# A change to a kernel

A Trainium2 kernel in raw Bass. Each change is traced through the code before it is run; then its result is given, and at the end why.

## The inputs

From the reference program:

~~~python
D_MODEL = 1024
BATCH = 1
SEQ = 256
DEPTH = 1
N_META = 16
BLOCK = 128
PREFIX = BLOCK
N_PAD = PREFIX - N_META
ATT_HEADS = 16
ATT_KV_HEADS = 2
ATT_GROUP = ATT_HEADS // ATT_KV_HEADS
ATT_HEAD_DIM = 64
WINDOW = 128
RET_HEADS = 4
RET_KEY_DIM = 128
RET_VALUE_DIM = 256
ATT_Q_W = ATT_HEADS * ATT_HEAD_DIM
ATT_KV_W = ATT_KV_HEADS * ATT_HEAD_DIM
RET_QK_W = RET_HEADS * RET_KEY_DIM
RET_V_W = RET_HEADS * RET_VALUE_DIM
GATE_W = 2 * D_MODEL
SPLIT_POINTS = (ATT_Q_W,
                ATT_Q_W + ATT_KV_W,
                ATT_Q_W + 2 * ATT_KV_W,
                ATT_Q_W + 2 * ATT_KV_W + RET_QK_W,
                ATT_Q_W + 2 * ATT_KV_W + 2 * RET_QK_W,
                ATT_Q_W + 2 * ATT_KV_W + 2 * RET_QK_W + RET_V_W,
                ATT_Q_W + 2 * ATT_KV_W + 2 * RET_QK_W + 2 * RET_V_W)
IN_WIDTH = ATT_Q_W + 2 * ATT_KV_W + 2 * RET_QK_W + 2 * RET_V_W + GATE_W
N_EXPERTS = 32
TOP_K = 4
D_FF = 1024
SWIGLU_ALPHA = 1.702
SWIGLU_LIMIT = 7.0
EPS = 1e-5
def setup_inputs(seed: int = 0) -> dict:
    key = jax.random.key(seed)
    ks = jax.random.split(key, 20)
    f32 = jnp.float32
    nrm = lambda k, s, sc: jax.random.normal(k, s, f32) * sc
    return {
        "x": nrm(ks[0], (BATCH, SEQ, D_MODEL), 1.0),
        "meta_tokens": nrm(ks[1], (N_META, D_MODEL), 1.0),
        "mix_norm_gain": 1.0 + nrm(ks[2], (DEPTH, D_MODEL), 0.02),
        "w_in": nrm(ks[3], (DEPTH, D_MODEL, IN_WIDTH), D_MODEL ** -0.5),
        "q_norm_gain": 1.0 + nrm(ks[4], (DEPTH, ATT_HEAD_DIM), 0.02),
        "k_norm_gain": 1.0 + nrm(ks[5], (DEPTH, ATT_HEAD_DIM), 0.02),
        "attn_sinks": nrm(ks[6], (DEPTH, ATT_HEADS), 0.5),
        "w_attn_branch": nrm(ks[7], (DEPTH, ATT_Q_W, D_MODEL), ATT_Q_W ** -0.5),
        "w_ret_branch": nrm(ks[8], (DEPTH, RET_V_W, D_MODEL), RET_V_W ** -0.5),
        "w_out": nrm(ks[9], (DEPTH, D_MODEL, D_MODEL), D_MODEL ** -0.5),
        "ffn_norm_gain": 1.0 + nrm(ks[10], (DEPTH, D_MODEL), 0.02),
        "w_router": nrm(ks[11], (DEPTH, D_MODEL, N_EXPERTS), D_MODEL ** -0.5),
        "b_router": nrm(ks[12], (DEPTH, N_EXPERTS), 0.01),
        "w_gate_up": nrm(ks[13], (DEPTH, N_EXPERTS, D_MODEL, 2 * D_FF), D_MODEL ** -0.5),
        "b_gate_up": nrm(ks[14], (DEPTH, N_EXPERTS, 2 * D_FF), 0.01),
        "w_down": nrm(ks[15], (DEPTH, N_EXPERTS, D_FF, D_MODEL), D_FF ** -0.5),
        "b_down": nrm(ks[16], (DEPTH, N_EXPERTS, D_MODEL), 0.01),
    }
def setup_inputs(seed=0):
    import zlib
    import numpy as np
    out = dict(_drawn_inputs(seed))
    spreads = {}
    factors = {'q_norm_gain': 6.981,
     'k_norm_gain': 4.021,
     'b_router': 3.115,
     'b_gate_up': 8.0,
     'b_down': 8.0}
    for name, (base, spread) in spreads.items():
        noise = np.random.default_rng([zlib.crc32(name.encode()), seed]).standard_normal(out[name].shape)
        drawn = base * np.exp(spread * noise) if base else spread * noise
        out[name] = __import__('jax').numpy.asarray(drawn.astype(out[name].dtype))
    for name, factor in factors.items():
        out[name] = (out[name] * factor).astype(out[name].dtype)
    return out
~~~

## The kernel

This version passes the check below. Parts that the changes do not touch are left out, as marked.

~~~python
from contextlib import ExitStack
import numpy as np
import concourse.bass as bass
from concourse import mybir
F32 = mybir.dt.float32
I32 = mybir.dt.int32
U32 = mybir.dt.uint32
ALU = mybir.AluOpType
ACT = mybir.ActivationFunctionType
AX = mybir.AxisListType
P = 128
D = 1024
KC = D // P
META, TOK = 16, 256
ALL = META + TOK
BLK = 128
HEADS, DH = 16, 64
PAIRS = HEADS // 2
RH, RDK, RDV = 4, 128, 256
EXPERTS, TOPK, FF = 32, 4, 1024
EPS = 1e-5
ALPHA, LIMIT = 1.702, 7.0
SLOTS = 12
DOUBLES, SPARES = SLOTS // 2, 3
HALF = KC // 2
UCOL = 256
CAP = 64
QUARTER = 32
VALUE_AT = (RH - 1) * QUARTER
B1K, B2K = META + BLK, META + 2 * BLK
SCW = B1K + B2K
ALIBI = B1K + 2 * BLK + B2K
ALIBI_AT = ((0, BLK), (B1K, B1K + 2 * BLK))
MASKED = -1.0e30
LOWEST = -3.0e38
TILES = (("ga", 0), ("wa", 0), ("ga", 1), ("wa", 1), ("gr", 0), ("wr", 0), ("gr", 1), ("wr", 1))
TILED = ("ga", "wa", "gr", "wr")
P1, P6, P7, P5, P3, P4, P2 = range(7)
GROUPS = 7
# ... lines 40 to 47 stand in the diff
        for half in range(2):
            kind = ("k", "v")[half] if u == "kv" else u
            n = seen.get(kind, 0)
            table.append((kind, n))
            seen[kind] = n + 1
    return table
CHUNKS = chunk_table()
def step_table():
    steps, unit_of, steps_before_free = [], {}, []
    for u in range(NU):
        kind, n = CHUNKS[2 * u]
        if kind in TILED:
# ... lines 60 to 71 left out
STEPS, UNIT_OF, FREE_AFTER = step_table()
AT = {c: i for i, c in enumerate(STEPS)}
NS = len(STEPS)
CONST_COLS = {}
def _const_layout():
    at = 0
    for name, n in (("ones", P), ("ident", P), ("heads2", P), ("halves", 2), ("eps", 1), ("eps64", 1), ("slopes", 2 * HEADS), ("fold", EXPERTS),
                    ("tri", P), ("from_1", TOK), ("alibi", ALIBI), ("decay", RH * TOK), ("decay_meta", RH * TOK)):
# ... lines 80 to 93 left out
def constants():
# ... lines 95 to 115 left out
    gamma = 1.0 - 2.0 ** (-5.0 - np.arange(RH))
# ... lines 117 to 121 left out
    by_quarter = np.zeros((P, RH * TOK))
    for h in range(RH):
        by_quarter[QUARTER * h:QUARTER * h + META, 0:TOK] = gamma[h] ** dm * scale
    put("decay_meta", by_quarter)
    return t.astype(np.float32)
def build(nc, xT, mix_w, consts, params, b_down, w_gate_up, w_down, out):
    with ExitStack() as ctx:
        def sem(name):
            return ctx.enter_context(nc.semaphore(name))
        ring = ctx.enter_context(nc.sbuf_tensor("ring", [P, SLOTS, 2048], F32))
        arena_bytes = 114304
        arena = ctx.enter_context(nc.sbuf_tensor("arena", [P, arena_bytes // 4], F32))
# ... lines 134 to 139 left out
        def cut(reg, at, shape, parts=P):
            n = int(np.prod(shape))
            v = reg[0:parts, at:at + n]
            if len(shape) == 2:
                return v.rearrange("p (a b) -> p a b", b=shape[1])
            if len(shape) == 3:
                return v.rearrange("p (a b c) -> p a b c", b=shape[1], c=shape[2])
            return v
        x_sb = cut(region(KC * ALL), 0, (KC, ALL))
        r_q = region(KC * TOK)
        qT, sig_rg = (cut(r_q, 0, (KC, TOK)) for _ in range(2))
        merged_tok = cut(r_q, 0, (2, D))
# ... lines 152 to 162 stand in the diff
        r_rq = region(RH * TOK + RH * ALL)
        rqT, rkT = cut(r_rq, 0, (RH, TOK)), cut(r_rq, RH * TOK, (RH, ALL))
        xeT = cut(r_rq, 0, (KC, 2 * CAP))
        rt = 1024
        chosen, wgt, posm = (cut(r_rq, rt + 64 + 64 * i, (2, EXPERTS)) for i in range(3))
        padded, marked = (cut(r_rq, rt + 864 + 72 * i, (2, EXPERTS + TOPK)) for i in range(2))
# ... lines 169 to 176 left out
        k_two = cut(r_rv, 0, (ALL,))
        v_kv = cut(r_rv, 2 * ALL, (2, P))
        v_meta = cut(r_rv, 2 * ALL + 2 * P, (P,))
        rv_tok, rv_meta = cut(r_rv, 0, (2, D)), cut(r_rv, 2 * D, (D,))
        gu_raw = cut(r_rv, 0, (16, P))
        r_p = region(2 * 2 * SCW + 4 * BLK + 6 * BLK)
        end_p = cursor[0]
        prob = cut(r_p, 0, (2, 2 * SCW))
        q_rows = cut(r_p, 1024, (2, TOK))
        meta_pair = cut(r_p, 2 * TOK, (2 * META,))
        def prob_of(i, b):
            at, n = ((0, B1K), (2 * B1K, B2K))[b]
            return prob[:, i % 2, at:at + 2 * n].rearrange("p (x c) -> p x c", x=2)
        probT_meta = cut(r_p, 4 * SCW, (TOK,))
        probT = cut(r_p, 4 * SCW + 4 * BLK, (6, BLK))
        sel, selw, selwT = cut(r_p, 0, (2, 2 * CAP)), cut(r_p, 256, (2, 2 * CAP)), cut(r_p, 512, (TOK,))
        rs, rs_meta = cut(r_p, 0, (RH, 3 * BLK)), cut(r_p, RH * 3 * BLK, (TOK,))
# ... lines 194 to 201 stand in the diff
        hsq = cut(r_rq, 0, (KC // 2, TOK))
        part_sq, part_logit = cut(r_rq, rt + 608, (TOK,)), r_mix[:, 0:TOK]
        par = region(N_PARAM)
        b_dn = cut(region(D), 0, (D,))
# ... lines 206 to 212 stand in the diff
        soft = region(40)
        s_max, s_neg, s_sink, s_esink, s_sum, s_den, s_rec = (cut(soft, 4 * i, (2, 2)) for i in range(7))
        eps_set = cut(soft, 28, (1,))
        def const(name, parts=P):
            at, n = CONST_COLS[name]
            return con[0:parts, at:at + n]
# ... lines 219 to 227 left out
        spare = (arena[:, end_p - 2048:end_p + 2048], arena[:, end_rg - 4096:end_rg], arena[:, decay_at:decay_at + 4096])
        assert len(spare) == SPARES and end_rg - 4096 >= at_att and decay_at + 2048 == at_con + N_CONST
        def param(name):
            at, n = PARAM_COLS[name]
            return par[:, at:at + n]
        ones, ident = const("ones"), const("ident")
        decay = const("decay").rearrange("p (h q) -> p h q", h=RH)
        decay_meta = const("decay_meta")[:, 0:TOK]
        def quarter(h, n=QUARTER):
            return slice(QUARTER * h, QUARTER * h + n)
        sinks = param("sinks").rearrange("p (j x) -> p j x", x=2)
        w_rt = param("w_router").rearrange("p (k e) -> p k e", k=KC)
        b_gu = param("b_gate_up").rearrange("p (j e c) -> p c e j", j=4, e=EXPERTS)
        b_gu_quarter = param("b_gate_up").rearrange("p (e c a) -> p a (e c)", e=EXPERTS, a=4)
        b_gu_by_row = cut(r_rq, 0, (4, 4 * EXPERTS))
        slopes = const("slopes").rearrange("p (b j x) -> p b j x", b=2, x=2)
        ps = ctx.enter_context(nc.psum_tensor("ps", [P, 8, 512], F32))
        PROJ, SCORE, PT_META, PT, PV = 0, 2, 4, 5, 7
        COUNT, WT, LOGIT = 2, 6, 3
        GATE, UP, DOWN, ADD, Y = 0, 2, 4, 6, 4
        folded, folded_sq = ps[:, COUNT, TOK:TOK + 2 * EXPERTS], ps[:, PROJ, 0:2]
        totals = ps[:, UP + 1, TOK:TOK + EXPERTS]
        add_ps = ps[:, ADD:ADD + 2, :].rearrange("p b (c t) -> p b c t", t=TOK)
        landed = [sem(f"landed{i}") for i in range(NP)]
        split_landed = sem("split_landed")
        spare_landed = [sem(f"spare_landed{i}") for i in range(SPARES)]
        pair_landed = [sem(f"pair_landed{i}") for i in range(DOUBLES)]
        tail_landed = [sem(f"tail_landed{i}") for i in range(2)]
        x_in = [sem(f"x_in{i}") for i in range(2)]
        first_landed = sem("first_landed")
# ... lines 258 to 266 left out
        proj_done, proj_read = sem("proj_done"), sem("proj_read")
# ... lines 268 to 276 left out
        rscored, rscore_read = sem("rscored"), sem("rscore_read")
        ret_done, ret_sq, ret_stat, ret_root, ret_ready = (sem("ret_done"), sem("ret_sq"), sem("ret_stat"),
                                                          sem("ret_root"), sem("ret_ready"))
        ret_halved, meta_scored, meta_read = sem("ret_halved"), sem("meta_scored"), sem("meta_read")
        gate_sig = sem("gate_sig")
        u_normal, x_summed, w_summed, last_summed = sem("u_normal"), sem("x_summed"), sem("w_summed"), sem("last_summed")
        merged_ready, merged_turned, merged_copied = sem("merged_ready"), sem("merged_turned"), sem("merged_copied")
        h_sq, h_root, h_r, u2_ready = sem("h_sq"), sem("h_root"), sem("h_r"), sem("u2_ready")
        u2_turned, u2tok_ready = sem("u2_turned"), sem("u2tok_ready")
# ... lines 286 to 293 left out
        bias_split, bias_in, added = sem("bias_split"), sem("bias_in"), sem("added")
        gathered, xe_ready = sem("gathered"), sem("xe_ready")
        half_gathered, half_ready = sem("half_gathered"), sem("half_ready")
        raw_copied, gu_turned, gate_read = sem("raw_copied"), sem("gu_turned"), sem("gate_read")
        up_biased, gate_ready = sem("up_biased"), sem("gate_ready")
        sig_ready, act_ready, eout_ready = sem("sig_ready"), sem("act_ready"), sem("eout_ready")
        selw_turned, selwT_ready = sem("selw_turned"), sem("selwT_ready")
        summed, stored = sem("summed"), sem("stored")
# ... lines 302 to 321 stand in the diff
            return u_sums if kind in ("ga", "gr") else y_sums
        def tile_weights(n):
            u = UNIT_OF[TILES[n] + (0,)]
            one, two = unit_weights(u), unit_weights(u + 1)
            b11, b21, b12, b22 = one[:, 0:HALF], one[:, HALF:KC], two[:, 0:HALF], two[:, HALF:KC]
            return b11, b12, b21, b22
        def weight_sums(n):
            return w_sums[:, n % 3, 0], w_sums[:, n % 3, 1], tile_weights(n)[1]
        def split_place(x, lo, hi):
            at = 2048 * x + lo
            return r_rv[:, at:at + hi - lo] if at < 3072 else r_gate[:, at - 3072:at - 3072 + hi - lo]
        def first_place(j):
            if j == 7:
                return spare[1], spare_landed[1], 16
            dst, arrived = homes[j]
            return dst, arrived, 16
        def place(m, q, odd=None):
            if isinstance(m, int):
                turn_no = 12 * m + q + 6
                dst, arrived = homes[turn_no % 8]
                return dst, arrived, 16 * (turn_no // 8 + 1)
            turn_no = 12 * odd + q + 6
            dst, arrived = homes[turn_no % 8]
            return dst, arrived, 24 * (m - odd) + 16 * (turn_no // 8 + 1)
        one_in = cut(r_p, 0, (TOK,))
        block = ctx.enter_context(nc.Block())
        @block.gpsimd
        def _(pool):
# ... lines 350 to 356 left out
            nc.gpsimd.tensor_copy(b_gu_by_row, b_gu_quarter).then_inc(bias_split, 1)
            for h in range(RH):
# ... lines 359 to 361 left out
            pool.wait_ge(rscored, RH)
            pool.wait_ge(meta_scored, 1)
            nc.gpsimd.memset(wgtT, 0.0).then_inc(bias_zeros, 1)
            nc.gpsimd.memset(padded[:, :, EXPERTS:], LOWEST)
            nc.gpsimd.memset(best[:, :, TOPK:], LOWEST).then_inc(lowest_set, 1)
        @block.sync
        def _(sp):
            for h in range(2):
# ... lines 370 to 385 stand in the diff
            def down_source(lap, q):
                g, x = divmod(q, 2)
                return w_down[bass.ds(2 * lap + x, 1), :, :].rearrange("o (g p j) n -> (o p) g (j n)", g=2, j=4)[:, g]
            def both_experts_source(lap, j):
                i, jj = divmod(j, 2)
                return w_gate_up[2 * lap:2 * lap + 2].rearrange("o (i p j) n -> p i j o n", i=4, j=2)[:, i, jj]
            def down_both_source(lap, g, i):
                return w_down[2 * lap:2 * lap + 2].rearrange("o (g p i j) n -> p g i o (j n)", g=2, i=2, j=2)[:, g, i]
            def slot_free(m, q):
                if isinstance(m, int) and m == 0:
                    sp.wait_ge(gu_used, q - 1)
                elif q >= 8:
                    sp.wait_ge(gu_used, 8 * m + q + 1)
                elif q < 4:
# ... lines 400 to 426 stand in the diff
                    if q < 8:
# ... lines 428 to 433 stand in the diff
                    slot_free(m, q)
                    if isinstance(m, int) and q < 4:
                        sp.dma_start(dst.rearrange("p (o n) -> p o n", o=2), both_experts_source(lap, q)).then_inc(arrived, 16)
                        continue
                    src = gate_up_source(lap, q) if q < 8 else down_source(lap_before, q - 8)
                    sp.dma_start(dst, src).then_inc(arrived, 16)
            def last_gate_up_units(m):
                for q in range(8):
                    dst, arrived, _ = place(m, q, 0)
                    slot_free(m, q)
                    if q < 4:
                        sp.dma_start(dst, gate_up_source(15, q)).then_inc(arrived, 16)
                    else:
                        sp.dma_start(dst.rearrange("p (o n) -> p o n", o=2), both_experts_source(15, q)).then_inc(arrived, 16)
            def last_down_units(m, odd, lap, first_q, pieces):
                for n in range(4):
                    dst, arrived, _ = place(m, first_q + n, odd)
                    slot_free(m, first_q + n)
                    src = down_both_source(lap, n // 2, n % 2)
                    dst = dst.rearrange("p (o n) -> p o n", o=2)
                    if n == 3 and pieces == 2:
                        for jj in range(2):
                            part = slice(jj * D, (jj + 1) * D)
# ... lines 457 to 462 stand in the diff
            sp.wait_ge(pairs_ready, 1)
            over = sp.value_load(over_i[0:1, :], min_val=0, max_val=48)
            last_m = sp.compute_val(over + 14)
            with sp.Fori(2, last_m, 2) as m:
                lap_0 = sp.compute_val(m & 15)
                lap_1 = sp.compute_val((m + 1) & 15)
                lap_2 = sp.compute_val((m + 2) & 15)
# ... lines 470 to 474 left out
            for b in range(4):
                sp.wait_ge(added, 4 * last_m + 1 + b)
                sp.dma_start(out[:, 2 * b:2 * b + 2], x_sb[:, 2 * b:2 * b + 2, META:ALL]).then_inc(stored, 16)
            sp.wait_ge(stored, 64)
        @block.tensor
        def _(pe):
            mm, turn = nc.tensor.matmul, nc.tensor.transpose
            def project(c, halfway=None, features=range(KC), final=True):
                kind, i = STEPS[c]
                u = UNIT_OF[kind, i]
                if features[0] == 0:
                    if c == 0:
                        pe.wait_ge(first_landed, 16)
                    elif CHUNKS[2 * u] == (kind, i):
                        pe.wait_ge(*unit_landed(u))
                    if c >= 2:
                        pe.wait_ge(proj_read, c - 1)
                half = CHUNKS[2 * u:2 * u + 2].index((kind, i))
                w = unit_weights(u)
                for k in features:
                    if k == KC // 2 and halfway is not None:
                        halfway()
                    if kind == "out":
                        rhs = mergedT[:, k]
                    elif kind in ("k", "v", "rk", "rv"):
                        rhs = u_sb[:, k]
                    else:
                        rhs = u_sb[:, k, META:ALL]
# ... lines 503 to 505 left out
            def multiply(kind, t, g):
# ... lines 507 to 511 left out
                if g == P1:
                    pe.wait_ge(*unit_landed(u))
                    if kind in ("ga", "gr"):
                        pe.wait_ge(u_normal, 1)
                    elif kind == "wa":
                        pe.wait_ge(att_read, PAIRS)
                    else:
                        pe.wait_ge(ret_ready, RH)
                    left, right = x[:, 0:HALF, first], b11
                elif g == P6:
                    pe.wait_ge(x_summed, {"ga": 1, "gr": 1, "wa": 2, "wr": 3}[kind])
# ... lines 523 to 536 left out
                pe.wait_ge(proj_read, c - 1)
# ... lines 538 to 540 left out
                last.then_inc(proj_done, 1)
            def whole(c, halfway=None):
                project(c, halfway).then_inc(proj_done, 1)
# ... lines 544 to 561 left out
            def mix_stats_folded():
                pe.wait_ge(part_copied, 1)
                mm(ps[:, SCORE, 0:ALL], one_in[:, 0:P], r_mix, start=True, stop=True).then_inc(mix_stat, 1)
                pe.wait_ge(landed[0], 16)
# ... lines 566 to 589 left out
            def scores(j):
                if j == 0:
                    pe.wait_ge(proj_read, AT[("rq", 0)])
# ... lines 593 to 629 left out
            def turn_value(i):
                bank = PT_META + i % 2
                pe.wait_ge(proj_read, AT[("rv", i)] + 1)
# ... lines 633 to 640 left out
            def ret_scores(h):
                if h == 0:
                    pe.wait_ge(score_read, PAIRS)
                else:
                    pe.wait_ge(rscore_read, h)
# ... lines 646 to 656 left out
            def retain_meta():
                pe.wait_ge(rscore_read, RH)
                pe.wait_ge(meta_read, 1)
                pe.wait_ge(rv_read, 2 * RH)
# ... lines 661 to 665 left out
            def retain(h):
# ... lines 667 to 673 left out
                last.then_inc(ret_done, 1)
# ... lines 675 to 690 left out
            mm(ps[:, PT + 1, 0:ALL], const("heads2"), sq[:, 0, 0:ALL], start=True, stop=True).then_inc(k_stat, 1)
            pe.wait_ge(proj_read, AT[("v", 0)] + 1)
            turn(ps[0:QUARTER, PT_META, 0:P], meta_pair, ident)
            turn(ps[:, PT, 0:P], tmp[:, 1, META:META + BLK], ident)
            turn(ps[:, PT, P:2 * P], tmp[:, 1, META + BLK:ALL], ident).then_inc(v_turned, 1)
# ... lines 696 to 762 left out
            pe.wait_ge(merged_ready, 4)
# ... lines 764 to 767 left out
            pe.wait_ge(merged_ready, 6)
            turn_merged(PV, (6, 7), (0, 1))
            multiply("wr", 1, P2)
            pe.wait_ge(merged_ready, 7)
# ... lines 772 to 787 left out
            pe.wait_ge(merged_ready, 8)
# ... lines 789 to 791 left out
            for k in range(2):
                project(AT[("out", k)], None, late).then_inc(proj_done, 1)
# ... lines 794 to 797 left out
            def turn_tokens(t):
                for k in range(KC):
                    last = turn(ps[:, Y + 2 * t + k // 4, (k % 4) * P:(k % 4 + 1) * P], u2T[:, k, t * P:(t + 1) * P], ident)
                last.then_inc(u2_turned, 1)
# ... lines 802 to 841 left out
            def landed_unit(where):
                dst, arrived, value = where
                pe.wait_ge(arrived, value)
                return dst
            def gate_up_both(j, home, columns, bank=GATE):
                if home is None:
                    pe.wait_ge(split_landed, 48)
# ... lines 849 to 930 left out
            def gather_some(bank, chunks, arrived):
                for at, c in enumerate(chunks):
                    last = gather_rows(bank, c, at)
                last.then_inc(arrived, 1)
# ... lines 935 to 1034 left out
        def _(act):
            A = nc.scalar.activation
            act.dma_start(par[:, 0:KC], params[:, 0:KC]).then_inc(gain_in, 16)
            for h in range(2):
                act.wait_ge(x_in[h], 16)
                A(xsq[:, 4 * h:4 * h + 4], x_sb[:, 4 * h:4 * h + 4], ACT.Square).then_inc(squared, 1)
# ... lines 1041 to 1043 left out
            A(r_mix, ps[:, SCORE, 0:ALL], ACT.Copy).then_inc(part_copied, 1)
            act.wait_ge(mix_stat, 1)
            act.wait_ge(ones_set, 2)
            A(root, ps[:, SCORE, 0:ALL], ACT.Sqrt, bias=eps_set, scale=1.0 / (QUARTER * D)).then_inc(mix_root, 1)
            act.wait_ge(early_in, 16)
            act.wait_ge(params_in, 16)
            act.wait_ge(proj_read, 1)
            A(sq[:, 0, 0:ALL], tmp[:, 0, 0:ALL], ACT.Square).then_inc(k_sq, 1)
            def query(j):
                c = AT[("q", j)]
                act.wait_ge(proj_done, c + 1)
# ... lines 1055 to 1058 left out
                A(q_squares[:, j % 4], ps[:, PROJ + c % 2, 0:TOK], ACT.Square).then_inc(q_sq, 1)
                act.wait_ge(proj_read, c)
                A(qT[:, j], ps[:, PROJ + c % 2, 0:TOK], ACT.Copy, scale=param("q_gain")).then_inc(proj_read, 1)
# ... lines 1062 to 1066 left out
            A(v_tok, ps[:, PV, 32:34], ACT.Square, scale=float(np.sqrt(DH * EPS))).then_inc(mix_root, 1)
            act.wait_ge(mix_r, 1)
            A(root, ps[:, PT + 1, 0:ALL], ACT.Sqrt, bias=const("eps"), scale=1.0 / DH).then_inc(k_root, 1)
            act.wait_ge(v_turned, 1)
            act.wait_ge(zeros_set, 1)
            A(v_meta[0:QUARTER], ps[0:QUARTER, PT_META, 0:P], ACT.Copy)
            A(v_kv, ps[:, PT, 0:2 * P].rearrange("p (c f) -> p c f", c=2), ACT.Copy).then_inc(v_ready, 1)
            for j in range(1, PAIRS):
                query(j)
                if j == 4:
                    A(q_rows[:, 0], ps[:, PV, 0:TOK], ACT.Copy).then_inc(q_copied, 1)
            act.wait_ge(q_stat, 2)
            A(q_rows[:, 1], ps[:, PV, TOK:2 * TOK], ACT.Copy).then_inc(q_copied, 1)
            act.wait_ge(q_turned, 1)
            act.wait_ge(mix_root, 2)
            for b in range(2):
                A(q_norm[:, b].rearrange("p (g a) x -> p g a x", g=2),
                  ps[:, PT_META].rearrange("p (g b a x) -> p b g a x", g=2, b=2, a=4)[:, b, :, :, 0:2], ACT.Sqrt,
                  bias=v_tok[:, b:b + 1]).then_inc(q_root, 1)
            for i in range(PAIRS + 1):
                if i > 0:
# ... lines 1088 to 1091 left out
                    A(probT_meta, ps[:, PT_META, 0:TOK], ACT.Copy)
                    A(probT.rearrange("p (x c) q -> p x (c q)", x=2), ps[:, PT:PT + 2, 0:3 * BLK],
                      ACT.Copy).then_inc(turn_read, 1)
                if i < PAIRS:
                    act.wait_ge(biased, i + 1)
                    for x in range(2):
                        for b in range(2):
                            v = prob_of(i, b)[:, x]
                            A(v, v, ACT.Exp, bias=s_neg[:, b, x:x + 1], scale=q_rho[:, b, i, x:x + 1],
                              accum_out=s_sum[:, b, x:x + 1])
                    A(s_esink, s_sink, ACT.Exp).then_inc(exped, 1)
                if i > 0:
                    act.wait_ge(att_done, i)
                    A(attT[:, i - 1], ps[:, PV, 0:TOK], ACT.Copy).then_inc(att_read, 1)
            def first_product(kind, t):
# ... lines 1107 to 1113 stand in the diff
            act.wait_ge(proj_read, AT[("rg", KC - 1)] + 1)
            for h in range(RH):
                A(sig_rg[:, 2 * h:2 * h + 2], rgT[:, 2 * h:2 * h + 2], ACT.Sigmoid).then_inc(sig_done, 1)
            gate("ga", 0)
            def value_read(i):
                act.wait_ge(rv_turned, i + 1)
# ... lines 1120 to 1122 left out
                A(rv_meta[rows, f], ps[rows, bank, 0:P], ACT.Copy)
                A(rv_tok[:, :, f], ps[:, bank, P:3 * P].rearrange("p (c f) -> p c f", c=2), ACT.Copy).then_inc(rv_read, 1)
            act.wait_ge(zeros_set, 2)
            for i in range(2 * RH - 1):
                value_read(i)
            first_product("wa", 0)
            value_read(2 * RH - 1)
            def ret_bank(h):
                return (SCORE, SCORE + 1, PT + 1, PV)[h]
            def ret_square(h):
                act.wait_ge(ret_done, h + 1)
                if h >= 2:
                    act.wait_ge(ret_stat, h - 1)
                A(sq[:, h % 2], ps[:, ret_bank(h)], ACT.Square).then_inc(ret_sq, 1)
            def ret_sqrt(h):
# ... lines 1138 to 1140 left out
                A(root[:, 0:TOK], ps[:, PT_META + h % 2, 0:TOK], ACT.Sqrt, bias=const("eps"),
# ... lines 1142 to 1146 left out
            first_product("ga", 1)
# ... lines 1148 to 1151 left out
            gate("ga", 1)
# ... lines 1153 to 1158 left out
            def merged_read(n, bank, chunks, tokens):
                act.wait_ge(merged_turned, n + 1)
                to = mergedT[:, chunks, tokens]
                A(to, ps[:, bank, 0:to.shape[1] * to.shape[2]].rearrange("p (c t) -> p c t", c=2),
                  ACT.Copy).then_inc(merged_copied, 1)
# ... lines 1164 to 1168 left out
            for k in range(KC):
                if k == 4:
                    act.wait_ge(routed, 1)
                if k == KC - 1:
                    act.wait_ge(logit_done, 1)
                    A(part_sq, ps[:, COUNT, 0:TOK], ACT.Copy).then_inc(parts_read, 1)
                act.wait_ge(proj_read, AT[("out", k)] + 1)
                A(hsq[:, k % 4], x_sb[:, k, META:ALL], ACT.Square).then_inc(h_sq, 1)
# ... lines 1177 to 1180 left out
            for t in range(2):
                act.wait_ge(u2_turned, t + 1)
# ... lines 1183 to 1186 left out
            for t in range(2):
                A(wgt[:, t], logits[:, t], ACT.Exp, bias=neg_top[:, t:t + 1]).then_inc(route_exp, 1)
            act.wait_ge(wgt_turned, 1)
            act.wait_ge(bias_zeros, 2)
            A(wgtT[0:EXPERTS], ps[0:EXPERTS, WT, 0:TOK], ACT.Copy).then_inc(wgtT_ready, 1)
            def raw_gate(n, bank=GATE):
                act.wait_ge(gu_used, 12 if isinstance(n, int) and n == 0 else 8 * n + 8)
                A(gu_raw[:, 0:8].rearrange("p (g j) f -> p g j f", g=2),
                  ps[:, bank:bank + 2].rearrange("p g (f j) -> p g j f", j=4), ACT.Copy).then_inc(raw_copied, 1)
            def gate_sigmoid(n):
                act.wait_ge(gate_ready, n + 1)
                A(e_sig, e_gate, ACT.Sigmoid, scale=ALPHA).then_inc(sig_ready, 1)
            def down_read(m):
                act.wait_ge(first_half, m + 1)
                A(e_out[:, 0:512], ps[:, DOWN], ACT.Copy).then_inc(eout_ready, 1)
                act.wait_ge(dn_used, 4 * m + 4)
                A(e_out[:, 512:D], ps[:, DOWN + 1], ACT.Copy).then_inc(eout_ready, 1)
            def weights_read(m):
                act.wait_ge(selw_turned, m + 1)
                A(selwT, ps[:, ADD, 0:TOK], ACT.Copy).then_inc(selwT_ready, 1)
# ... lines 1207 to 1228 left out
        def _(dve):
# ... lines 1230 to 1244 left out
            def evict(c, dst):
                n = dst.shape[-1]
                dve.wait_ge(proj_done, c + 1)
                V.tensor_tensor(dst, ps[:, PROJ + c % 2, 0:n], r_mix[:, ALL - n:ALL], ALU.mult).then_inc(proj_read, 1)
            evict(0, tmp[:, 0, 0:ALL])
            dve.wait_ge(proj_done, 2)
# ... lines 1251 to 1255 left out
            dve.wait_ge(proj_read, 2)
# ... lines 1257 to 1264 left out
            def sums_of(x, to):
# ... lines 1266 to 1269 left out
                V.tensor_tensor(to[:, 3], a12, to[:, 1], ALU.subtract).then_inc(x_summed, 1)
# ... lines 1271 to 1275 left out
            def sum_weights(n, part):
                b11, b12, b21, b22 = tile_weights(n)
                t1, t2_t4, t3 = weight_sums(n)
                if part == 0:
                    u = UNIT_OF[TILES[n] + (P1,)]
                    dve.wait_ge(*unit_landed(u))
                    dve.wait_ge(*unit_landed(u + 1))
                    if n >= 3:
                        dve.wait_ge(proj_done, AT[TILES[n - 3] + (P2,)] + 1)
# ... lines 1285 to 1290 left out
            def last_sum(n):
                dve.wait_ge(proj_done, AT[TILES[n] + (P6,)] + 1)
# ... lines 1293 to 1325 left out
            evict_first = AT[("rq", 0)]
            dve.wait_ge(proj_read, evict_first)
            dve.wait_ge(bias_in, 16 * 16)
            for i in range(PAIRS):
                c = AT[("rq", 0)] + 2 * i
# ... lines 1331 to 1339 left out
                normalise(i)
                if i in (4, 5, 6):
                    sum_weights(0, i - 4)
            def quadrant(of, g):
                b, lo = {P5: (1, UCOL), P3: (0, UCOL), P4: (1, 0), P2: (0, 0)}[g]
# ... lines 1345 to 1352 stand in the diff
                if g == P1:
                    last = V.tensor_copy(one, b)
                elif g == P6:
                    last = V.tensor_tensor(two, one, b, ALU.add)
                elif g == P7:
                    last = V.tensor_tensor(three, two, b, ALU.add)
                elif g == P5:
                    V.tensor_tensor(quadrant(to, g), three, b, ALU.add)
                    last = V.tensor_tensor(four, two, b, ALU.add)
                else:
                    last = V.tensor_tensor(quadrant(to, g), {P3: four, P4: three, P2: one}[g], b, ALU.add)
                last.then_inc(proj_read, 1)
                if g in (P5, P3, P4, P2) and kind in ("wa", "wr"):
                    dve.wait_ge(gate_sig, t + 1 if kind == "wa" else t + 3)
                    dve.wait_ge(proj_read, c + 1)
# ... lines 1368 to 1374 stand in the diff
            last_sum(0)
            for g in (P7, P5, P3, P4, P2):
                combine("ga", 0, g)
            for h in range(RH):
                for v in range(2):
# ... lines 1380 to 1382 left out
                    if i == 0:
                        dve.wait_ge(att_done, PAIRS)
                    evict(AT[("rv", i)], tmp[:, i % 2, VALUE_AT:VALUE_AT + ALL])
                    if v == 0:
                        dve.wait_ge(rscored, h + 1)
                        V.tensor_tensor(rs[:, h, 0:TOK], ps[:, SCORE, 0:TOK], decay[:, h], ALU.mult)
                        V.tensor_tensor(rs[:, h, TOK:TOK + BLK], ps[:, SCORE, TOK:TOK + BLK], decay[:, h, 0:BLK],
                                        ALU.mult).then_inc(rscore_read, 1)
                        if h == 0:
                            dve.wait_ge(meta_scored, 1)
                            V.tensor_tensor(rs_meta, ps[:, SCORE + 1, 0:TOK], decay_meta, ALU.mult).then_inc(meta_read, 1)
                    if i == 1:
                        dve.wait_ge(att_read, PAIRS)
                        sums_of(attT, y_sums)
                    elif i in (2, 3, 4):
                        sum_weights(1, i - 2)
                    elif i >= 5:
                        sum_weights(2, i - 5)
                dve.wait_ge(sig_done, h + 1)
                link(V.tensor_tensor(rgT[:, 2 * h:2 * h + 2], rgT[:, 2 * h:2 * h + 2], sig_rg[:, 2 * h:2 * h + 2], ALU.mult))
# ... lines 1403 to 1405 left out
            def ret_out(h):
                bank = (SCORE, SCORE + 1, PT + 1, PV)[h]
                rr = tmp[:, 0, 0:TOK]
                g = rgT[:, 2 * h:2 * h + 2]
                link(V.tensor_tensor(g, g, rr.rearrange("p (o t) -> p o t", o=1).to_broadcast([P, 2, TOK]), ALU.mult))
                V.tensor_tensor(g, g, ps[:, bank].rearrange("p (v t) -> p v t", v=2), ALU.mult).then_inc(ret_ready, 1)
            combine("wa", 0, P6)
# ... lines 1413 to 1434 left out
            for n in range(3, 8):
# ... lines 1436 to 1443 left out
                if n == 4:
                    dve.wait_ge(proj_done, AT[("wa", 1, P3)] + 1)
# ... lines 1446 to 1452 left out
            def merge(c):
                i = STEPS[c][1]
                b = ps[:, PROJ + c % 2, 0:TOK]
                dve.wait_ge(proj_done, c + 1)
                h = x_sb[:, i, META:ALL]
                V.tensor_tensor(h, h, b, ALU.add).then_inc(proj_read, 1)
                dve.wait_ge(proj_read, c + 1)
                V.tensor_scalar(u2T[:, i], h, param("ffn_gain")[:, i:i + 1], None, ALU.mult).then_inc(u2_ready, 1)
# ... lines 1461 to 1592 left out
def _chunk_columns():
    q, kv, rq, rv = HEADS * DH, 2 * DH, RH * RDK, RH * RDV
# ... lines 1595 to 1606 left out
def kernel(**inputs):
# ... lines 1608 to 1617 left out
    mix_w = np.empty((NU, P, KC, UCOL), np.float32)
    for c, (kind, i) in enumerate(CHUNKS):
        w = full[kind][:, i * P:(i + 1) * P] if kind in full else w_in[:, columns(kind, i)]
        mix_w[c // 2, :, :, (c % 2) * P:(c % 2 + 1) * P] = w.reshape(KC, P, P).transpose(1, 0, 2)
    mix_w = mix_w.reshape(NU, P, KC * UCOL)
# ... lines 1623 to 1643 left out
~~~

## The check

Each version is built for the chip and then run in the instruction-level simulator with its race detector on. The run must end, and the outputs must be finite and agree with the reference within bounds. A version can fail by a data race, a semaphore race, a deadlock, NaN or inf, wrong values, a read of memory that it has not written, or a refusal by the build. The simulator fills memory that was never written with NaN and refuses most reads of bytes that still belong to an earlier tile. The race detector takes semaphore waits and drains, with what follows from them, as order. Queue order serves between TensorE's matmuls and transposes, except in the row-tile case below; on another engine it does not order a compute instruction's write after an earlier compute instruction's read, whatever the distance. It also counts as data races, when nothing orders them, two engines on one PSUM bank and 32-partition quadrant, reads included; two matmuls from different row tiles of one tiling mode into one bank and quadrant; and two Pool instructions in which different Q7 cores both read or both write the same 16 partitions, the cores being counted from each operand's start partition. A wait on an engine's compute instruction covers its earlier compute instructions. Most reads of SBUF or PSUM bytes last written under another tensor's name are refused, padding included.

## Change 1, to the kernel above

~~~diff
--- before.py
+++ after.py
@@ -40,8 +40,9 @@
 UNITS = (["kv"] + ["q"] * 4 + ["rq"] * 2 + ["rk"] * 2 + ["rg"] * 4 + ["ga"] * 2 + ["rv"] * 4
          + ["wa"] * 2 + ["ga"] * 2 + ["wa"] * 2 + (["gr"] * 2 + ["wr"] * 2) * 2 + ["out"] * 4)
 NU = len(UNITS)
-PLACES = (0, 2, 3, 4, 5, 6)
+PLACES = (0, 1, 2, 3, 4, 5)
 NP = len(PLACES)
+EARLY = (24, 26, 30, 34)
 def chunk_table():
     seen, table = {}, []
     for u in UNITS:
@@ -152,11 +153,11 @@
         u2tok = cut(r_q, 0, (2, D))
         at_att = cursor[0]
         r_att = region(KC * ALL)
-        xsq, attT = cut(r_att, 0, (KC, ALL)), cut(r_att, 0, (PAIRS, TOK))
+        xsq, attT, mergedT = cut(r_att, 0, (KC, ALL)), cut(r_att, 0, (PAIRS, TOK)), cut(r_att, 0, (KC, TOK))
         e_gate, e_up = (cut(r_att, 1024 * i, (8, 2 * CAP)) for i in range(2))
         r_rg = region(KC * TOK)
         end_rg = cursor[0]
-        rgT = cut(r_rg, 0, (KC, TOK))
+        rgT, u2T = (cut(r_rg, 0, (KC, TOK)) for _ in range(2))
         e_sig, e_act = (cut(r_rg, 1024 * i, (8, 2 * CAP)) for i in range(2))
         r_gate = region(4 * TOK)
         gate_sb, e_out = cut(r_gate, 0, (2, 2 * TOK)), cut(r_gate, 0, (D,))
@@ -194,8 +195,6 @@
         r_tmp = region(4 * 2 * TOK)
         tmp, sq = (cut(r_tmp, 1024 * i, (2, 2 * TOK)) for i in range(2))
         q_squares = cut(r_tmp, 1024, (4, TOK))
-        partial = (cut(r_tmp, 1024, (4, TOK)), cut(r_p, 4 * TOK + 3 * TOK, (4, TOK)))
-        gated = cut(r_tmp, 0, (2, 2 * TOK))
         r_mix = region(ALL)
         root = region(ALL)
         xeT_1 = cut(arena[:, cursor[0] - 2 * ALL:cursor[0]], 0, (4, 2 * CAP))
@@ -206,7 +205,7 @@
         at_con = cursor[0]
         con = region(N_CONST)
         r_u = region(KC * ALL)
-        u_sb, u2T = cut(r_u, 0, (KC, ALL)), cut(r_u, 0, (KC, TOK))
+        u_sb = cut(r_u, 0, (KC, ALL))
         small = region(96)
         q_norm, q_rho, q_slope = (cut(small, 32 * i, (2, PAIRS, 2)) for i in range(3))
         v_tok = region(2)
@@ -302,20 +301,24 @@
         vec_step = sem("vec_step")
         def double(d):
             return ring[:, 2 * d:2 * d + 2].rearrange("p a b -> p (a b)")
-        homes = ((double(1), pair_landed[1]), (double(4), pair_landed[4]), (double(5), pair_landed[5]),
-                 (spare[0], spare_landed[0]), (double(2), pair_landed[2]), (double(3), pair_landed[3]),
-                 (double(0), pair_landed[0]), (spare[2], spare_landed[2]))
+        homes = ((spare[2], spare_landed[2]), (spare[0], spare_landed[0]), (double(4), pair_landed[4]),
+                 (double(3), pair_landed[3]), (double(0), pair_landed[0]), (double(5), pair_landed[5]),
+                 (double(1), pair_landed[1]), (double(2), pair_landed[2]))
         def unit_place(u):
             return ring[:, PLACES[u % NP]]
         def unit_landed(u):
             return landed[u % NP], 16 * (u // NP + 1)
         def unit_weights(u):
             return unit_place(u).rearrange("p (k n) -> p k n", k=KC)
-        u_norm = ring[:, 1].rearrange("p (k t) -> p k t", k=KC)
-        mergedT = ring[:, 1].rearrange("p (k t) -> p k t", k=KC)
-        w_sums = ring[:, 7:10].rearrange("p i (j k n) -> p i j k n", j=2, k=HALF)
-        u_sums = ring[:, 10].rearrange("p (s k t) -> p s k t", s=4, k=HALF)
+        u_norm = ring[:, 10].rearrange("p (k t) -> p k t", k=KC)
+        w_sums = ring[:, 6:9].rearrange("p i (j k n) -> p i j k n", j=2, k=HALF)
+        u_sums = ring[:, 9].rearrange("p (s k t) -> p s k t", s=4, k=HALF)
         y_sums = ring[:, 11].rearrange("p (s k t) -> p s k t", s=4, k=HALF)
+        in_tmp, in_p, in_att, in_norm = r_tmp[:, 1024:], r_p[:, 7 * TOK:], r_att, ring[:, 10]
+        def partial(n):
+            return cut((in_tmp, in_p, in_p, in_p, in_att, in_att, in_att, in_norm)[n], 0, (4, TOK))
+        def gated(n):
+            return cut({5: in_att, 7: in_norm}[n], 1024, (2, 2 * TOK))
         def tile_operand(kind):
             return u_norm if kind in ("ga", "gr") else attT if kind == "wa" else rgT
         def tile_sums(kind):
@@ -370,16 +373,6 @@
                 sp.dma_start(x_sb[:, 4 * h:4 * h + 4], xT[:, 4 * h:4 * h + 4]).then_inc(x_in[h], 16)
             sp.dma_start(ring[:, 0, 0:1024], mix_w[0, :, 0:1024]).then_inc(first_landed, 16)
             sp.dma_start(ring[:, 0, 1024:2048], mix_w[0, :, 1024:2048]).then_inc(landed[0], 16)
-            for u in range(1, NU):
-                if u == NP:
-                    sp.wait_ge(bias_split, 1)
-                    to = param("b_gate_up").rearrange("p (j n) -> p j n", j=4)
-                    for a in range(4):
-                        for j in range(4):
-                            sp.dma_start(to[QUARTER * a:QUARTER * (a + 1), j], b_gu_by_row[j:P:4, a]).then_inc(bias_in, 16)
-                if u >= NP:
-                    sp.wait_ge(proj_done, FREE_AFTER[u - NP])
-                sp.dma_start(unit_place(u), mix_w[u]).then_inc(unit_landed(u)[0], 16)
             def gate_up_source(lap, q):
                 i, x = divmod(q, 2)
                 return w_gate_up[bass.ds(2 * lap + x, 1), :, :].rearrange("o (i p j) n -> (o p) i (j n)", i=4, j=2)[:, i]
@@ -400,27 +393,40 @@
                     sp.wait_ge(gu_used, 8 * m + q + 5)
                 else:
                     sp.wait_ge(dn_used, 4 * m + q - 7)
+            def first_unit(j):
+                dst, arrived, _ = first_place(j)
+                sp.dma_start(dst.rearrange("p (o n) -> p o n", o=2), both_experts_source(0, j)).then_inc(arrived, 16)
+            def split_unit(x, lo, hi):
+                sp.dma_start(split_place(x, lo, hi), both_experts_source(0, 6)[:, x, lo:hi]).then_inc(split_landed, 16)
+            def behind_values():
+                sp.wait_ge(proj_done, AT[("rv", KC - 1)] + 1)
+                sp.wait_ge(rscore_read, RH)
+                sp.wait_ge(meta_read, 1)
+                first_unit(0)
+            def behind_retention():
+                sp.wait_ge(ret_done, RH)
+                split_unit(0, 0, 2048)
+                split_unit(1, 0, 1024)
+            def behind_attention():
+                sp.wait_ge(proj_read, AT[("wa", 1, P2)] + 1)
+                first_unit(1)
+            def behind_sums():
+                sp.wait_ge(proj_done, AT[("gr", 1, P3)] + 1)
+                first_unit(2)
             def first_units():
-                for j in (0, 1, 2, 7, 3, 6, 4, 5):
-                    if j in (0, 1, 2, 7):
-                        sp.wait_ge(proj_done, AT[("wr", 1, P2)] + 1)
-                    elif j == 3:
-                        sp.wait_ge(merged_ready, 8)
-                    elif j == 6:
-                        src = both_experts_source(0, 6)
-                        for x, (lo, hi) in ((0, (0, 2048)), (1, (0, 1024)), (1, (1024, 2048))):
-                            sp.dma_start(split_place(x, lo, hi), src[:, x, lo:hi]).then_inc(split_landed, 16)
-                        continue
-                    else:
-                        sp.wait_ge(proj_done, FREE_AFTER[34 + (j - 4)])
-                    dst, arrived, _ = first_place(j)
-                    sp.dma_start(dst.rearrange("p (o n) -> p o n", o=2), both_experts_source(0, j)).then_inc(arrived, 16)
+                sp.wait_ge(proj_done, AT[("wr", 1, P4)] + 1)
+                first_unit(3)
+                sp.wait_ge(proj_done, AT[("wr", 1, P2)] + 1)
+                first_unit(4)
+                sp.wait_ge(merged_ready, 8)
+                first_unit(5)
+                split_unit(1, 1024, 2048)
             def second_units():
                 for q in range(12):
                     if q == 0:
+                        sp.wait_ge(proj_done, FREE_AFTER[33])
+                    elif q == 1:
                         sp.wait_ge(proj_done, NS)
-                    elif q == 1:
-                        sp.wait_ge(u2_turned, 2)
                     else:
                         slot_free(0, q)
                     dst, arrived, _ = place(0, q)
@@ -428,6 +434,9 @@
                         sp.dma_start(dst.rearrange("p (o n) -> p o n", o=2), both_experts_source(1, q)).then_inc(arrived, 16)
                     else:
                         sp.dma_start(dst, down_source(0, q - 8)).then_inc(arrived, 16)
+                    if q == 1:
+                        sp.wait_ge(u2_turned, 2)
+                        first_unit(7)
             def pair_units(m, odd, lap, lap_before):
                 for q in range(12):
                     dst, arrived, _ = place(m, q, odd)
@@ -457,6 +466,19 @@
                             sp.dma_start(dst[:, :, part], src[:, :, part]).then_inc(tail_landed[jj], 16)
                     else:
                         sp.dma_start(dst, src).then_inc(arrived, 16)
+            early_units = {EARLY[0]: behind_values, EARLY[1]: behind_retention, EARLY[2]: behind_attention, EARLY[3]: behind_sums}
+            for u in range(1, NU):
+                if u in early_units:
+                    early_units[u]()
+                if u == NP:
+                    sp.wait_ge(bias_split, 1)
+                    to = param("b_gate_up").rearrange("p (j n) -> p j n", j=4)
+                    for a in range(4):
+                        for j in range(4):
+                            sp.dma_start(to[QUARTER * a:QUARTER * (a + 1), j], b_gu_by_row[j:P:4, a]).then_inc(bias_in, 16)
+                if u >= NP:
+                    sp.wait_ge(proj_done, FREE_AFTER[u - NP])
+                sp.dma_start(unit_place(u), mix_w[u]).then_inc(unit_landed(u)[0], 16)
             first_units()
             second_units()
             pair_units(1, 1, 2, 1)
@@ -1107,7 +1129,7 @@
                 c = AT[kind, t, P1]
                 act.wait_ge(proj_done, c + 1)
                 act.wait_ge(proj_read, c)
-                A(partial[1][:, 0], ps[:, PROJ + c % 2, 0:UCOL], ACT.Copy).then_inc(proj_read, 1)
+                A(partial(TILES.index((kind, t)))[:, 0], ps[:, PROJ + c % 2, 0:UCOL], ACT.Copy).then_inc(proj_read, 1)
             def gate(kind, t):
                 act.wait_ge(proj_read, AT[kind, t, P2] + 1)
                 A(gate_sb, gate_sb, ACT.Sigmoid).then_inc(gate_sig, 1)
@@ -1345,8 +1367,9 @@
                 return of[:, b, lo:lo + UCOL]
             def combine(kind, t, g):
                 c, n = AT[kind, t, g], TILES.index((kind, t))
-                one, two, three, four = (partial[min(n, 1)][:, i] for i in range(4))
-                to = {"ga": gate_sb, "gr": gate_sb, "wa": merged_tok[:, :, t * 2 * UCOL:(t + 1) * 2 * UCOL], "wr": gated}[kind]
+                one, two, three, four = (partial(n)[:, i] for i in range(4))
+                part = merged_tok[:, :, t * 2 * UCOL:(t + 1) * 2 * UCOL]
+                to = gate_sb if kind in ("ga", "gr") else part if kind == "wa" else gated(n)
                 b = ps[:, PROJ + c % 2, 0:UCOL]
                 dve.wait_ge(proj_read, c)
                 dve.wait_ge(proj_done, c + 1)
@@ -1368,7 +1391,7 @@
                     q = quadrant(to, g)
                     link(V.tensor_tensor(q, q, quadrant(gate_sb, g), ALU.mult))
                     if kind == "wr":
-                        m = quadrant(merged_tok[:, :, t * 2 * UCOL:(t + 1) * 2 * UCOL], g)
+                        m = quadrant(part, g)
                         V.tensor_tensor(m, m, q, ALU.add).then_inc(merged_ready, 1)
             for g in (P1, P6):
                 combine("ga", 0, g)
~~~

### Trace

1. The hunks in order.
- `PLACES` becomes ring slots 0..5, and `EARLY` is added.
- `mergedT` moves to `r_att` and `u2T` to `r_rg`. The old `partial` and `gated` go.
- `homes` is permuted. `u_norm` goes to slot 10, `w_sums` to slots 6..8 and `u_sums` to slot 9; `y_sums` stays in slot 11.
- `partial(n)` and `gated(n)` now lie in `r_tmp`, `r_p`, `r_att` or slot 10.
- The SP loop over units moves below the helpers and gains four early hooks.
- `first_units` and `second_units` get new waits.
- ACT `first_product` and DVE `combine` use the new functions.

2. Unit numbering, from `UNITS`: kv 0, q 1-4, rq 5-6, rk 7-8, rg 9-12, ga 13-14, rv 15-18, wa 19-20, ga 21-22, wa 23-24, gr 25-26, wr 27-28, gr 29-30, wr 31-32, out 33-36. So `NU` = 37. With `PLACES[u % NP]` and NP = 6, the last units sit as 30→slot 0, 31→1, 32→2, 33→3, 34→4, 35→5, 36→0. Slots 6..11 hold `w_sums` (3), `u_sums`, `u_norm` and `y_sums`. These are disjoint, and twelve slots are used.

3. Hook at u = 24. `first_unit(0)` writes `homes[0]` = `spare[2]`, which is 4096 columns from `decay_at`: `decay`, `decay_meta` and the first 2048 columns of `r_u`. Who still reads them? DVE reads `decay` up to `rscore_read` 4 and `decay_meta` up to `meta_read` 1, and SP waits for both. PE reads `u_sb` last for rv, and SP waits `AT[("rv", KC - 1)] + 1`. `u2T` no longer lives there. Can the wait hang? DVE increments `rscore_read` for h = 3 at i = 6, before the rv 7 eviction, and waits only for units 21 and 22 in `sum_weights(2, 0)`. Those are loaded before u = 24, so no cycle appears.

4. Hook at u = 26. `split_unit(0, 0, 2048)` and `split_unit(1, 0, 1024)` go to `r_rv[0:2048]` and `[2048:3072]`, the bytes of `rv_tok` and `rv_meta`. `ret_done` 4 covers the retention matmuls reading them. The third piece, offset 3072, falls in `r_gate` and waits `merged_ready` 8, after the last product with `gate_sb`. `split_landed` still totals 48, the value in `gate_up_both`. The PE position of `retain(3)` is left out; no printed line places it behind unit 26.

5. Hook at u = 30. `first_unit(1)` writes `spare[0]`. `r_p` has 1664 + 1280 = 2944 columns, so this is `r_p[896:2944]` and all 2048 of `r_tmp`. `partial(0)` is `r_tmp[1024:2048]`, and `partial(1..3)` is `r_p[1792:2816]`. The last access for tile 3 is DVE's own combine of P2, whose `last.then_inc(proj_read, 1)` is what `AT[("wa", 1, P2)] + 1` waits for. Tiles 4 and up have left this region. `sel`, `selw` and `selwT` end at column 768, below 896. The printed accesses close here.

6. Hook at u = 34. `first_unit(2)` writes `double(4)`, slots 8 and 9. Slot 8 is `w_sums[:, 2]`, used by tiles 2 and 5 only. Slot 9 is `u_sums`; `sums_of` builds four sums, the fourth being a12 minus the second. Is P3 the last group taking one? The order is P1, P6, P7, P5, P3, P4, P2, and DVE itself waits for P3 of `wa` 1 at n == 4, apparently to reuse the sums. The operands of P4 and P2 are in left-out lines, so this rests on that pattern.

7. `first_units`, first trip. The wait on wr 1 P4, then `first_unit(3)` to `double(3)`, slots 6 and 7: `w_sums` rows 0 and 1. Tile 6 uses row 0 and tile 7 row 1. What remains is P2, whose weights would be a plain quadrant of the loaded units. This agrees with the printed grouping.

8. `first_units`, second trip. `sp.wait_ge(proj_done, AT[("wr", 1, P2)] + 1)` and then `first_unit(4)`. `homes[4]` is `(double(0), pair_landed[0])`, and `double(0)` is `ring[:, 0:2]`, slots 0 and 1. Slot 1 last held unit 31 (wr 1), finished at this wait. Slot 0, by step 2, holds unit 36, the last out unit, with chunks out 6 and out 7. Is unit 36 consumed by then? Its load is issued in the loop `for u in range(1, NU)`, ahead of `first_units()`, after `FREE_AFTER[30]`. PE reads it in `project` through `w = unit_weights(u)` for out 6 and 7.

9. Could those reads precede wr 1 P2? `project` of out takes `rhs = mergedT[:, k]`, and PE issues `multiply("wr", 1, P2)` before its waits on `merged_ready` 7 and 8. Only then do even out 0 and 1 finish, with `late`. `second_units` treats `NS` as the end of the last projection. So out 6 and 7 are read well after the count SP waits for. A cross-check on the numbering: q == 0 loads `homes[6]`, slots 2 and 3, after `FREE_AFTER[33]`, which fits unit 33 in slot 3. q == 1 loads `homes[7]`, slots 4 and 5, after `NS`, which fits 34 and 35. The former homes kept `double(0)` at index 6, behind `NS`, for unit 36. That guard has gone from slot 0.

10. Does some other wait order it? Between the load of unit 36 and `first_unit(4)`, SP waits only for gr 1 P3 (before unit 34) and wr 1 P4 and P2. None is unit 36's arrival or the out 7 count. The Trainium skill's DMA page says that two DMAs through one queue are not ordered and that only the completion semaphore orders them. So the two writes of slot 0 are unordered, and the new write is also unordered with PE's reads of out 6 and 7. If the expert weights land first or midway, the out projection is wrong as well; the race exists on every schedule.

11. Remaining places. `first_unit(5)` takes slots 10 and 11 after `merged_ready` 8, past `partial(7)`, `gated(7)` and `y_sums`. `partial(7)` overwrites `u_norm` only after wr 1 P1, later than all gr products. `partial(4)` overwrites `attT` after gr 0 P1, later than wa 1. `mergedT` shares `r_att[0:2048]` with `partial(4..6)` and `gated(5)`; turning starts at `merged_ready` 4, and whether gr 1 is over then depends on left-out lines. `u2T` over `rgT` is written by `merge` after an out projection, past wr 1. `first_unit(7)` to `spare[1]` follows `u2_turned` 2, after the PE reads of `u2T` and `mergedT`.

12. Weighing. Steps 3 to 7 close on printed waits, with a few left-out positions. Step 8 does not: `double(0)` is refilled at wr 1 P2 while unit 36 is still arriving in, or being read from, slot 0. Wrong values may follow, but the detector should report the unordered access first. The forecast is a data race on ring slot 0 between the load of expert weights and unit 36.

Verdict before the run: it fails with a data race (chance of passing: 4 in 100).

### Result

The version failed with a data race.

~~~text
RaceCondition: Single-core race (core 0)
WRITE(ring) without proper synchronization with prior op WRITE(ring) that updates landed0 to 112, but this WRITE only waited on landed0 >= 96. Both are SDMA packets (numbered per (queue, engine) ring, over the whole run, in the order their producers registered them): prior is packets on HWDGE queue of SP (qSPDynamicHW) engines 0,1,2,3,4,5,6,7,8,9,10,11,12,13,14,15 (#60 on engine 0); current is packets on HWDGE queue of SP (qSPDynamicHW) engines 0,1,2,3,4,5,6,7,8,9,10,11,12,13,14,15 (#62 on engine 0): same ring (engine 0), but no packet from #60 up to (not including) #62 carries DMB or WB, and  [cut]
Prior Instruction I-173 :  SP DMACopy wait:S[proj_done]>=83 out=[dt.float32@ring_set:[[24576, 128], [1, 2048]]] in=[dt.float32@in_mix_w_set+9437184:[[2048, 128], [1, 2048]]] queue=qSPDynamicHW mode=Copy oob_is_err=True cce_op=AluOpType.bypass single_packet=False ant_dge_precooked=True  update:S[landed0]+=16
Current Instruction I-177 :  SP DMACopy wait:S[proj_done]>=90 out=[dt.float32@ring_set:[[24576, 128], [2048, 2], [1, 2048]]] in=[dt.float32@in_w_gate_up_set+1048576:[[4096, 128], [2097152, 2], [1, 2048]]] queue=qSPDynamicHW mode=Copy oob_is_err=True cce_op=AluOpType.bypass single_packet=False ant_dge_precooked=True  update:S[pair_landed0]+=16
~~~

## Trying a fix

Step 10 found it: I-173, raising landed0 to 112, loads unit 36, and I-177 is `first_unit(4)`; the message's end is cut. Home 4 needs slots retired by wr 1 P2: place units 31-32, 33-34, 35-36 as pairs, preserving early loading.

~~~diff
--- before.py
+++ after.py
@@ -41,5 +41,5 @@
          + ["wa"] * 2 + ["ga"] * 2 + ["wa"] * 2 + (["gr"] * 2 + ["wr"] * 2) * 2 + ["out"] * 4)
 NU = len(UNITS)
-PLACES = (0, 1, 2, 3, 4, 5)
+PLACES = (0, 2, 3, 4, 5, 1)
 NP = len(PLACES)
 EARLY = (24, 26, 30, 34)
@@ -303,6 +303,6 @@
             return ring[:, 2 * d:2 * d + 2].rearrange("p a b -> p (a b)")
         homes = ((spare[2], spare_landed[2]), (spare[0], spare_landed[0]), (double(4), pair_landed[4]),
-                 (double(3), pair_landed[3]), (double(0), pair_landed[0]), (double(5), pair_landed[5]),
-                 (double(1), pair_landed[1]), (double(2), pair_landed[2]))
+                 (double(3), pair_landed[3]), (double(1), pair_landed[1]), (double(5), pair_landed[5]),
+                 (double(2), pair_landed[2]), (double(0), pair_landed[0]))
         def unit_place(u):
             return ring[:, PLACES[u % NP]]
@@ -425,5 +425,5 @@
                 for q in range(12):
                     if q == 0:
-                        sp.wait_ge(proj_done, FREE_AFTER[33])
+                        sp.wait_ge(proj_done, FREE_AFTER[34])
                     elif q == 1:
                         sp.wait_ge(proj_done, NS)
~~~

Slots 2 and 3 now end with units 31 and 32, retired at wr 1 P2; slots 4 and 5 with 33 and 34, covered by `FREE_AFTER[34]`; slots 0 and 1 with 35 and 36, covered by `NS`. Unit 0 stays in slot 0, and each home keeps its own semaphore, so the counts stand. The left-out turning of `mergedT` over `partial(6)` and a left-out literal slot remain the risks, so a pass is likely but not certain. Chance of passing: 80 in 100.

The patched version passed the check.

The pass confirms the re-pairing: home 4 now takes the slots of units 31 and 32, and unit 36's slot is refilled only after `NS`. This cures the fault; the patched version was not run on a chip. Given up is one wait: `q == 0` waits `FREE_AFTER[34]`, one unit later than in the change. Holding `first_unit(4)` until `NS` would, by the printed waits, also remove this race (not run), but would release that load only after the last projection. The three hunks were not tested alone.

## Why change 1 failed

The deciding rule is on the Trainium skill's DMA page: being on one queue does not order a DMA's write after an earlier DMA's write. The order has to come from a wait on the first DMA's full completion, made directly or through a count that is itself ordered after it. The starting kernel put expert weights in slot 0 only after `NS`, a count that PE reaches only after it has waited for unit 36 and read it.

A chip could be harmed: PE reads out 6 and 7 after the count that releases the overwrite, and nothing orders that overwrite against unit 36's load or those reads (not run).

The trace in hindsight. The forecast was right, and by the right cause: steps 8 to 10 found slot 0 refilled under unit 36.

Step 10 is false in two places. The first is "Between the load of unit 36 and `first_unit(4)`, SP waits only for gr 1 P3 (before unit 34)". That wait precedes unit 34 and so also the load of unit 36; only wr 1 P4 and P2 lie between. The second is that the out projection is wrong if the expert weights land first: unit 36 then lands over them, so the out projection reads its own weights and the expert weights are the ones lost. The out projection goes wrong where expert weights land over unit 36 before PE has read it. The conclusion stands.

Steps 4, 6, 7 and 11 rested on left-out lines: the place of `retain(3)`, the operands of P4 and P2, and whether gr 1 is over before `mergedT` is written. The patched version keeps the four `EARLY` hooks and the layouts of the sums, `partial`, `gated` and `mergedT` as the change set them, and shows no race or deadlock there. The trace named no second fault, and the run showed none.

To carry over. When a rotation of load slots or the list of refill homes is permuted, compute for each refilled slot the last unit mapped to it modulo the rotation, and check that the refill's wait covers that unit's arrival and its last read, not only those of its neighbour in the pair.
